# A change to a kernel

A Trainium2 kernel in Tile. Each change is traced through the code before it is run; then its result is given, and at the end why.

## The inputs

From the reference program:

~~~python
D_MODEL = 2048
BATCH = 1
SEQ = 256
DEPTH = 2
HEAD_DIM = 128
ROPE_THETA = 10000.0
BLOCK_Q = 128
EPS = 1e-6
NEG_INF = -1e30
A_HEADS = 8
A_KV_HEADS = 2
IDX_HEADS = 16
IDX_DIM = 128
IDX_TOPK = 256
CONV_CH = 1024
CONV_WIDTH = 31
C_HEADS = 8
N_BRANCH = 3
A_WIDTH = A_HEADS * HEAD_DIM
A_KV_WIDTH = A_KV_HEADS * HEAD_DIM
C_WIDTH = C_HEADS * HEAD_DIM
SPLITS = (A_WIDTH, A_KV_WIDTH, A_KV_WIDTH, A_WIDTH,
          IDX_HEADS * IDX_DIM, IDX_DIM, IDX_HEADS,
          2 * CONV_CH, CONV_CH,
          C_WIDTH, C_WIDTH, C_WIDTH, C_WIDTH,
          N_BRANCH * D_MODEL)
IN_WIDTH = sum(SPLITS)
kernel_name = "hybrid_dsa_conformer_stickbreak_block"
_drawn_inputs = setup_inputs
def setup_inputs(seed: int = 0) -> dict:
    key = jax.random.key(seed)
    ks = jax.random.split(key, 14)
    f32 = jnp.float32
    nrm = lambda k, shape, scale: jax.random.normal(k, shape, f32) * scale
    return {
        "x": nrm(ks[0], (BATCH, SEQ, D_MODEL), 1.0),
        "norm_w": 1.0 + nrm(ks[1], (DEPTH, D_MODEL), 0.02),
        "w_in": nrm(ks[2], (DEPTH, D_MODEL, IN_WIDTH), D_MODEL ** -0.5),
        "conv_w": nrm(ks[3], (DEPTH, CONV_WIDTH, 1, CONV_CH), CONV_WIDTH ** -0.5),
        "conv_b": nrm(ks[4], (DEPTH, CONV_CH), 0.01),
        "conv_ln_w": 1.0 + nrm(ks[5], (DEPTH, CONV_CH), 0.02),
        "conv_ln_b": nrm(ks[6], (DEPTH, CONV_CH), 0.01),
        "w_a_out": nrm(ks[7], (DEPTH, A_WIDTH, D_MODEL), A_WIDTH ** -0.5),
        "w_b_out": nrm(ks[8], (DEPTH, CONV_CH, D_MODEL), CONV_CH ** -0.5),
        "w_c_out": nrm(ks[9], (DEPTH, C_WIDTH, D_MODEL), C_WIDTH ** -0.5),
        "w_out": nrm(ks[10], (DEPTH, D_MODEL, D_MODEL), (2.0 * D_MODEL) ** -0.5),
        "final_norm_w": 1.0 + nrm(ks[11], (D_MODEL,), 0.02),
    }
def setup_inputs(seed=0):
    import zlib
    import numpy as np
    out = dict(_drawn_inputs(seed))
    spreads = {}
    factors = {'norm_w': 4.499, 'conv_b': 8.0, 'conv_ln_w': 8.0, 'conv_ln_b': 8.0, 'final_norm_w': 2.91}
    for name, (base, spread) in spreads.items():
        noise = np.random.default_rng([zlib.crc32(name.encode()), seed]).standard_normal(out[name].shape)
        drawn = base * np.exp(spread * noise) if base else spread * noise
        out[name] = __import__('jax').numpy.asarray(drawn.astype(out[name].dtype))
    for name, factor in factors.items():
        out[name] = (out[name] * factor).astype(out[name].dtype)
    return out
~~~

## The kernel

This version passes the check below. Parts that the changes do not touch are left out, as marked.

~~~python
from contextlib import ExitStack, contextmanager, nullcontext
from functools import partial
import concourse.bass as bass
import concourse.tile as tile
from concourse import mybir
from concourse._compat import with_exitstack
F32 = mybir.dt.float32
F32R = mybir.dt.float32r
AF = mybir.ActivationFunctionType
ALU = mybir.AluOpType
AX = mybir.AxisListType
P = 128
S = 256
NT = S // P
D = 2048
KD = D // P
CW = 1024
KC = CW // P
DEPTH = 2
NH = 8
NIH = 16
TOPK = 64
TAPS = 31
PRE = 2
LATER = 10
URGENT = 10 ** 6
PAD = TAPS - 1
EPS = 1e-6
NEG = -1e30
TAKEN = -3e38
SCALE = float(128 ** -0.5)
WI_SCALE = float(16 ** -0.5 * 128 ** -0.5)
O_QA, O_KA, O_VA, O_ZA = 0, 1024, 1280, 1536
O_QI, O_KI, O_WI = 2560, 4608, 4736
O_UA, O_UG, O_ZB = 4752, 5776, 6800
O_QC, O_KC, O_VC, O_ZC, O_G = 7824, 8848, 9872, 10896, 11920
P_CW, P_CB, P_LW, P_LB, P_END = 0, 248, 256, 264, 272
C_NW, C_ID, C_ONE, C_CB, C_SM, C_UP, C_COS, C_SIN, C_PR = (
    0, 32, 160, 288, 544, 672, 800, 1056, 1312)
C_END = C_PR + DEPTH * P_END
@with_exitstack
def trunk(ctx: ExitStack, tc: tile.TileContext, x, w_in, xt, w_a, w_b, w_c, w_out,
          fnw, consts, out):
    nc = tc.nc
    cp = ctx.enter_context(tc.tile_pool(name="consts", bufs=1))
    wp = ctx.enter_context(tc.tile_pool(name="weights", bufs=1))
    sp = ctx.enter_context(tc.tile_pool(name="slots", bufs=1))
    tp = ctx.enter_context(tc.tile_pool(name="temps", bufs=1))
    dp = ctx.enter_context(tc.tile_pool(name="scratch", bufs=1, space=bass.MemoryType.DRAM))
    ap = ctx.enter_context(tc.tile_pool(name="acc", bufs=2, space=bass.MemoryType.PSUM))
    mp = ctx.enter_context(tc.tile_pool(name="mm", bufs=2, space=bass.MemoryType.PSUM))
    cst = cp.tile([P, C_END], F32, name="cst")
    xin = x.rearrange("(t p) d -> p t d", p=P)
    first = [None]
    def queued():
        return tc.issue_after(first[0].ins) if first[0] is not None else nullcontext()
    x0n = cp.tile([P, C_ID + S], F32, name="x0n")
    idle = tp.tile([P, P], F32, tag="dg", bufs=1, name="idle")
    nc.vector.memset(idle, 0.0)
    eps = cp.tile([P, 1], F32, name="eps")
# ... lines 61 to 64 left out
    upper_r, ones_r = (cp.tile([P, P], F32R, name=n) for n in ("upper_r", "ones_r"))
    def heads(a, n):
        return a.unsqueeze(1).to_broadcast([a.shape[0], n, a.shape[-1]])
    smask2 = heads(cst[:, C_SM:C_SM + P], 2)
# ... lines 69 to 71 left out
    def nm(s):
        uid[0] += 1
        return f"{s}_{uid[0]}"
    def slot(dt=F32):
        return sp.tile([P, KC, S], dt, tag="s8", bufs=12, name=nm("s8"))
    def big():
        return [slot(), slot()]
    def at(b, k):
        return b[k // KC][:, k % KC, :]
    def parts(n, own=()):
        own = list(own)
        return own + [slot(F32R).rearrange("p (k w) t -> p k w t", w=2) for _ in range(n // 4 - len(own))]
    def part(b, i, k, n=1, ts=slice(0, S)):
        return b[k // 4][:, k % 4:k % 4 + n, i, ts]
    def hi(b, k, n=1, ts=slice(0, S)):
        return part(b, 0, k, n, ts)
    def lo(b, k, n=1, ts=slice(0, S)):
        return part(b, 1, k, n, ts)
    def split_at(b, k, n, src, ts=slice(0, S)):
        split(hi(b, k, n, ts), lo(b, k, n, ts), src)
    def mm_tile():
        return mp.tile([P, 1024], F32, tag="mm", name=nm("mm"))
    def acc_tile():
        return ap.tile([P, 2, 512], F32, tag="acc", name=nm("acc"))
    def t4():
        return tp.tile([P, 1024], F32, tag="t4", bufs=4, name=nm("t4"))
    def ev():
        return tp.tile([P, 512], F32, tag="ev", bufs=3, name=nm("ev"))
    def small(w=16, bufs=8):
        return tp.tile([P, w], F32, tag=f"sm{w}", bufs=bufs, name=nm("sm"))
# ... lines 102 to 104 left out
    def advance(e):
        try:
            e[1] = count[0] + next(e[0])
        except StopIteration:
            stages.remove(e)
    pending = []
    @contextmanager
    def behind():
        with tc.high_priority(), tc.issue_after(newest_parts[0].ins), tc.issue_after(newest_parts[1].ins):
            yield
    def step_on(e):
        with behind():
            try:
                e[0] = count[0] + next(e[1])
            except StopIteration:
                pending.remove(e)
    def settle():
        while pending:
            step_on(pending[0])
    def background(mm):
        while pending and pending[0][0] <= count[0]:
            step_on(pending[0])
        for e in stages[:2]:
            if e[1] <= count[0]:
                with tc.issue_after(mm.ins):
                    advance(e)
                break
    def start(gen):
        stages.append([gen, 0])
    def finish():
        while stages:
            advance(stages[0])
    hold = [False]
    def drain(after):
        if hold[0]:
            return
        while waiting and waiting[0][0] <= 0:
            with tc.issue_after(after.ins):
                for f in waiting.pop(0)[1]:
                    f()
            break
        for it in waiting:
            it[0] -= 1
    def flush():
        with tc.issue_after(newest_parts[1].ins):
            while waiting:
                for f in waiting.pop(0)[1]:
                    f()
    newest = [None]
    newest_parts = [None, None]
    def load_unit(w, k0, kn, segs, dst=None):
        n = sum(c for _, c in segs)
        raw = wp.tile([P, kn, n], F32, tag="raw", bufs=4, name=nm("raw"))
        if dst is None:
            dst = (wp.tile([P, kn, n], F32R, tag=t, bufs=3, name=nm(t)) for t in ("wh", "wl"))
# ... lines 160 to 176 left out
    def high(u):
        with tc.high_priority():
            newest_parts[0] = nc.scalar.copy(u[1], u[0])
    def low(u):
        with tc.high_priority():
            newest_parts[1] = sub = nc.vector.tensor_sub(u[2], u[0], u[1].bitcast(F32))
        drain(sub)
    def unit(*args, **kw):
        u = load_unit(*args, **kw)
        high(u)
        low(u)
        return u[1:]
    def mult(o, lhsT, rhs, start, stop):
        newest[0] = nc.tensor.matmul(o, lhsT, rhs, start=start, stop=stop, skip_group_check=True)
        return newest[0]
    def chunk_T(w, c0, n, act, nk):
        acc = acc_tile()
        nf = n // P
# ... lines 195 to 208 left out
    def away(srcs, tmp):
        n = len(srcs)
        tmp = tmp.rearrange("p (t b k i) -> p t b k i", b=4, k=4, i=32)
        z = dp.tile([n, 4, 32, 4, P], F32, tag="z", bufs=4, name=nm("z"))
        with tc.high_priority():
            for t, src in enumerate(srcs):
                nc.vector.transpose(tmp[:, t].rearrange("p b k i -> p k b i"),
                                    src.rearrange("p k (b c) -> p k b c", b=4, c=32))
            for a in range(4):
                nc.gpsimd.dma_start(z[:, :, :, a, :].rearrange("t b c e -> c (t b) e"),
                                    tmp[a * 32:(a + 1) * 32].rearrange("c t b k i -> c (t b) (k i)"))
        return z
    def back(z, y):
        nc.gpsimd.dma_start(y.rearrange("p (t a) k i -> p t (a k i)", a=4), z.rearrange("t b c a e -> (b c) t (a e)"))
    def turned(srcs, use, later=LATER, tmp=None):
        n = len(srcs)
        if tmp is None:
            tmp = tp.tile([P, n * 512], F32, tag="zt", bufs=1, name=nm("zt"))
        z = away([v.rearrange("p (k e) -> p k e", k=4) for v in srcs], tmp)
        def rest():
            y = tp.tile([P, n * 4, 4, 32], F32, tag="zy", bufs=1, name=nm("zy"))
            back(z, y)
            yield later - 2
            yield from use(y)
        pending.append([count[0] + 2, rest()])
    def by_feature(y):
        return y.rearrange("p u k i -> p k u i")
    def blocks(v):
        return v.rearrange("p k (u i) -> p k u i", i=32)
    def chunk_F(w, c0, act, nk, use, later=LATER):
        turned(chunk_N(w, [(c0, 512)], act, nk), use, later)
    def total(acc, dst):
        with tc.high_priority():
            nt = acc.shape[2] // 2
            nc.scalar.copy(dst, acc[:, :, nt:])
            nc.vector.tensor_add(dst, acc[:, :, :nt], dst)
    def summed(acc):
        nf = acc.shape[1]
        v = ev()[:, :nf * acc.shape[2] // 2]
        v3 = v.rearrange("p (f t) -> p f t", f=nf)
        total(acc, v3)
        return v, v3
    def chunk_first(act, units):
# ... lines 252 to 265 left out
        return [acc[:, t, :] for t in range(NT)]
    def token_products(accs, n, w_, act, k0, ku, nk, ts):
        for i, j in ((0, 0), (1, 0), (0, 1)):
            for t, acc in zip(ts, accs):
                for k in range(ku):
                    a = part(act, i, k0 + k, 1, slice(t * P, (t + 1) * P))[:, 0, :]
                    mm = mult(acc[:, :n], a, w_[j][:, k, :], k0 + k == 0 and i == 0 and j == 0,
                              k0 + k == nk - 1 and j == 1)
        return mm
    def token_accs():
        acc = acc_tile()
        return [acc[:, t, :] for t in range(NT)]
    def chunk_N(w, segs, act, nk, ku=2, accs=None, ks=None):
        n = sum(c for _, c in segs)
        if accs is None:
            accs = token_accs()
        for k0 in range(*(ks or (0, nk)), ku):
            background(token_products(accs, n, unit(w, k0, ku, segs), act, k0, ku, nk, range(NT)))
        return accs
    def rsqrt_mean(ssum, n, buf=None):
        w_ = ssum.shape[-1]
        if buf is None:
# ... lines 288 to 297 left out
    def warm_sqrt():
        d = small(1)
        tc.keep_in_program_order(nc.scalar.activation(d, eps, AF.Sqrt))
    def diag_cols(r):
        dg = tp.tile([P, S], F32, tag="dg", bufs=1, name=nm("dg"))
        with tc.high_priority(offset=URGENT):
            for t in range(NT):
                nc.vector.tensor_scalar(dg[:, t * P:(t + 1) * P], ident, r[:, t:t + 1], None, op0=ALU.mult)
        return dg
    def split(h, l, src):
        nc.scalar.copy(h, src)
        nc.vector.tensor_sub(l, src, h.bitcast(F32))
    def pair(n):
        return tuple(tp.tile([P, n], F32R, tag=t, bufs=1, name=nm(t)) for t in ("ph", "pl"))
    def rope_F(dst, y):
        s = t4().rearrange("p (u k i) -> p u k i", k=4, i=32)
        nc.scalar.copy(s[0:64], y[64:128])
        nc.scalar.copy(s[64:128], y[0:64])
        yield 1
        c, d = (v.rearrange("p (u i) -> p u i", i=32).unsqueeze(2).to_broadcast([P, S // 32, 4, 32])
                for v in (cos1, sin1))
        nc.vector.tensor_mul(y, y, c)
        nc.vector.tensor_mul(s, s, d)
        nc.vector.tensor_add(blocks(dst), by_feature(y), by_feature(s))
    def rope(acc, *dsts):
        a, a3 = summed(acc)
        nh, nt = a3.shape[1:]
# ... lines 325 to 341 left out
    def sigmoid_of(y):
        sg = t4().rearrange("p (u k i) -> p u k i", k=4, i=32)
        nc.scalar.activation(sg, y, AF.Sigmoid)
        return sg
    def gate(c0, o, b, w, hx, done=None):
        def use(k, y):
            sg = sigmoid_of(y)
            yield 1
            while done is not None and done.count(k // 4) < NT:
                advance(stages[0])
            nc.vector.tensor_mul(y, y, sg)
            nc.vector.tensor_mul(y, y, blocks(o[:, k:k + 4, :]).rearrange("p k u i -> p u k i"))
            split(blocks(hi(b, k, 4)), blocks(lo(b, k, 4)), by_feature(y))
        for k in range(0, KC, 4):
            chunk_F(w, c0 + k * P, hx, KD, partial(use, k), LATER + 2 if k else LATER - 1)
    def tap(yT, cv, pr, c, q):
        wq = pr[:, P_CW + c * TAPS + q:P_CW + c * TAPS + q + 1]
        o = cv[:, c, :]
        if q == 0:
            nc.vector.tensor_scalar(o, yT[:, c, 0:S], wq, pr[:, P_CB + c:P_CB + c + 1], op0=ALU.mult, op1=ALU.add)
        else:
            nc.vector.scalar_tensor_tensor(o, yT[:, c, q:q + S], wq, o, op0=ALU.mult, op1=ALU.add)
    def x_squares(xc, ssq, q, ts, offset=URGENT):
        n = xc[0].shape[-1]
        sq = ev()
        with tc.high_priority(offset=offset):
            for xt, t in zip(xc, ts):
                nc.scalar.activation(sq[:, :n], xt, AF.Square, accum_out=ssq[:, t, q:q + 1])
    def x_turn(xc, ps=None, k0=0, k1=4):
        if ps is None:
            ps = mm_tile().rearrange("p (k t) -> p k t", t=S)
        for kk in range(k0, k1):
            for i in range(NT):
                nc.tensor.transpose(ps[:, kk, i * P:(i + 1) * P], xc[:, i, kk * P:(kk + 1) * P], ident)
        return ps
    def x_parts(ps, xn, k, nw, n):
        xT, ux = xn
        xs = xT[k // KC][:, k % KC:k % KC + n, :]
        nc.vector.tensor_mul(xs, ps, nw[:, k:k + n].unsqueeze(2).to_broadcast([P, n, S]))
        split_at(ux, k, n, xs)
    def x_parts_F(xn, k, nw, y):
        xT, ux = xn
        xs = xT[k // KC][:, k % KC:k % KC + 4, :]
        nc.vector.tensor_mul(blocks(xs), by_feature(y), nw[:, k:k + 4].unsqueeze(2).unsqueeze(3).to_broadcast([P, 4, S // 32, 32]))
        split_at(ux, k, 4, xs)
        yield 0
    def ssq_total(ssq):
        s = small(2)[:, :ssq.shape[1]]
        with tc.high_priority(offset=URGENT):
            nc.vector.reduce_sum(s, ssq, axis=AX.X)
        return s
    x1 = dp.tile([NT, P, D], F32, name="x1")
    xn = (big(), parts(KD))
    def load_x(k, n=2):
        with tc.high_priority(offset=URGENT), queued():
            first[0] = nc.sync.dma_start(xn[0][k // KC][:, k % KC:k % KC + n, :], xt[:, C_ID + k * S:C_ID + (k + n) * S].rearrange("p (k t) -> p k t", t=S))
# ... lines 398 to 402 left out
    for layer in range(DEPTH):
# ... lines 404 to 407 left out
        hx = parts(KD)
        xT, ux = xn
        rb = tp.tile([P, S], F32, tag="rb", bufs=1, name=nm("rb"))
        seg = [[(O_UG, 512)], [(O_UA, 512)]]
        with tc.manual_schedule(engines={nc.vector.engine}), ExitStack() as order:
            def scale_x(i):
                k = i * 2
                xs = xT[k // KC][:, k % KC:k % KC + 2, :]
                if layer:
                    nc.vector.tensor_mul(xs, xs, heads(rb, 2))
                else:
                    for j in range(2):
                        nc.vector.scalar_tensor_tensor(xs[:, j, :], x_at(k + j), nw[:, k + j:k + j + 1], rb,
                                                       op0=ALU.mult, op1=ALU.mult)
                nc.scalar.copy(hi(hx, k, 2), xs)
            def low_x(i):
                k = i * 2
                xs = xT[k // KC][:, k % KC:k % KC + 2, :]
                nc.vector.tensor_sub(lo(hx, k, 2), xs, hi(hx, k, 2).bitcast(F32))
            def spread(dg):
                rps = mm_tile()
                with tc.high_priority(offset=URGENT), tc.issue_after(newest[0].ins):
                    nc.tensor.matmul(rps[:, :S], ones, dg, start=True, stop=True)
                nc.scalar.copy(rb, rps[:, :S])
            sgs = [ev() for _ in range(2)]
            def follow(k0):
                u = k0 // 2
                if u > 1:
                    scale_x(u - 2)
                if u > 2:
                    low_x(u - 3)
                if u == 4:
                    for t in range(NT):
                        nc.scalar.activation(sgs[t], ga[t], AF.Sigmoid, scale=state["r"][:, t:t + 1])
                root = total_square if layer == 0 else None
                return advance_units(k0)[0], root if u == 0 else (lambda: spread(state["dg"])) if u == 1 else None
            todo = [(k, 2, seg[0]) for k in range(0, KD, 2)] + [(k, 2, seg[1]) for k in range(0, KD, 2)]
            loaded, ready = [], []
            def load(n=1):
                for _ in range(n):
                    if todo:
                        loaded.append(load_unit(w, *todo.pop(0)))
            def convert(n=1):
                for _ in range(n):
                    if loaded:
                        u = loaded.pop(0)
                        high(u)
                        low(u)
                        ready.append(u)
            def advance_units(k0):
                load()
                convert()
                return next_unit(k0), None
            def next_unit(k0):
                _, wh, wl = ready.pop(0)
                return [(k0 + k, (wh[:, k, :], wl[:, k, :])) for k in range(wh.shape[1])]
            state = {}
            def x_at(k):
                return xT[k // KC][:, k % KC, :] if layer or k else x0n[:, C_ID:]
            def x_high(k):
                for j in range(k, k + 2):
                    nc.scalar.activation(hi(ux, j)[:, 0, :], x_at(j), AF.Copy, scale=nw[:, j:j + 1])
            def x_low(k):
                for j in range(k, k + 2):
                    nc.vector.scalar_tensor_tensor(lo(ux, j)[:, 0, :], x_at(j), nw[:, j:j + 1],
                                                   hi(ux, j)[:, 0, :].bitcast(F32), op0=ALU.mult, op1=ALU.subtract)
# ... lines 474 to 491 left out
            def step(k):
                x_high(k)
                high(loaded[0])
                x_low(k)
                low(loaded[0])
                ready.append(loaded.pop(0))
                for q in {4: (0,), 6: (2, 4), 8: (6,), 10: (8,), 12: (10, 12), 14: (14,)}.get(k, ()):
                    x_square(q)
            def total_square():
                ps = mm_tile()
                for t in range(NT):
                    nc.tensor.matmul(ps[:, t:t + 1], state["sum"][:, t * P:(t + 1) * P], ones[:, :1], start=True, stop=True)
                state["r"] = rsqrt_mean(ps[:, :NT], D)
                state["dg"] = diag_cols(state["r"])
# ... lines 506 to 524 left out
                    def between():
                        step(2)
                        load_x(6)
                        load()
# ... lines 529 to 540 left out
            def start_1(k0):
                if k0 == 6:
                    x_parts(x_turn(tail), xn, 12, nw, 4)
                if k0 == 14:
                    state["r"] = rsqrt_mean(ssq_total(ssq), D)
                    state["dg"] = diag_cols(state["r"])
                return advance_units(k0)
# ... lines 548 to 564 left out
        yT = sp.tile([P, KC, S + PAD], F32, tag="yT", bufs=1, name=nm("yT"))
        nc.vector.memset(yT[:, :, 0:PAD], 0.0)
        cv = slot()
        def taps(j, yT=yT, cv=cv, pr=pr):
            ops = []
            for c in range(j * 4, j * 4 + 4, 2):
                for q in range(TAPS):
                    for d in range(2):
                        ops.append(partial(tap, yT, cv, pr, c + d, q))
            while ops:
                n = 1 + (len(waiting) % 3 > 0)
                waiting.append([4, ops[:n]])
                ops = ops[n:]
        def use_u(j, y, yT=yT):
            nc.scalar.copy(blocks(yT[:, j * 4:j * 4 + 4, PAD:]), by_feature(y))
            taps(j)
            yield 0
# ... lines 582 to 596 left out
        qi0 = slot().rearrange("p a b -> p (a b)")
        ks = slot(F32R)
        ki = [ks[:, i:i + 1, :] for i in range(2)]
        hold[0] = True
        def use_i(h, e, y, qi=qi, qi0=qi0):
            nt = S - TOPK
            nc.vector.tensor_add(y[:, 4:6], y[:, 4:6], y[:, 6:8])
# ... lines 604 to 619 left out
        for h in range(0, NIH, 4):
# ... lines 621 to 637 left out
            with tc.high_priority():
                nc.scalar.copy(e, low_)
            turned([acc[:, 0, :], acc[:, 1, :]], partial(use_i, h, e), LATER + 1)
        kiT = sp.tile([P, 1, S], F32, tag="kiT", bufs=1, name=nm("kiT"))
        rope(chunk_T(w, O_KI, P, hx, KD), kiT)
        with tc.high_priority():
            split(*ki, kiT)
        va = [sp.tile([P, NT, 2 * P], F32R, tag=v, bufs=1, name=nm(v)) for v in ("vah", "val")]
        wi = small(NIH, 2)
        wi2 = tp.tile([P, NIH // 2], F32, tag="wi2", bufs=1, name=nm("wi2"))
        a = chunk_N(w, [(O_VA, 256), (O_WI, NIH)], hx, KD)
        for t in range(NT):
            with tc.high_priority():
                split(va[0][:, t, :], va[1][:, t, :], a[t][:, :256])
                ws = a[t][:, 256:256 + NIH]
                if t:
                    nc.scalar.mul(wi, ws, WI_SCALE)
                else:
                    for j in range(2):
                        nc.scalar.mul(wi2[j * TOPK:(j + 1) * TOPK, :],
                                      ws[TOPK:P, :].rearrange("p (i j) -> p i j", j=2)[:, :, j], WI_SCALE)
        kaT = sp.tile([P, 2, S], F32, tag="kaT", bufs=1, name=nm("kaT"))
        rope(chunk_T(w, O_KA, 256, hx, KD), kaT)
        qk = slot(F32R)
        split(qk[:, 0:2, :], qk[:, 2:4, :], kaT)
        bias = {}
        def choose(sc, bs, cb, rows):
            for _ in range(TOPK // 8):
                m8 = small(8)[rows, :]
                nc.vector.max(m8, sc)
                nc.vector.match_replace(sc, m8, sc, TAKEN)
            nc.vector.tensor_scalar(bs, sc, -2e38, NEG, op0=ALU.is_gt, op1=ALU.mult)
            nc.vector.tensor_tensor(bs, bs, cb, op=ALU.min)
        def index_first(qi0=qi0, kiT=kiT, wi2=wi2, bias=bias):
            cb = cst[:, C_CB + P:C_CB + S]
            sc = tp.tile([P, S], F32, tag="sc", bufs=2, name=nm("sc"))[:, :P]
            bs = tp.tile([P, S], F32, tag="bias", bufs=2, name=nm("bias"))
            for g in range(2):
                ps = mm_tile()
                for q in range(4):
                    nc.tensor.matmul(ps[:, q * P:(q + 1) * P], qi0[:, (g * 4 + q) * P:(g * 4 + q + 1) * P], kiT[:, 0, :P],
                                     start=True, stop=True)
                rl = t4()[:, :512]
                nc.scalar.activation(rl, ps[:, :512], AF.Relu)
                for q in range(4):
                    i = g * 4 + q
                    if i == 0:
                        nc.vector.tensor_scalar(sc, rl[:, :P], wi2[:, :1], None, op0=ALU.mult)
                    else:
                        nc.vector.scalar_tensor_tensor(sc, rl[:, q * P:(q + 1) * P], wi2[:, i:i + 1], sc,
                                                       op0=ALU.mult, op1=ALU.add)
                yield 3
            up = slice(TOPK, P)
            nc.scalar.copy(bs[up, :P], sc[:TOPK, :])
            nc.vector.tensor_add(sc[up, :], sc[up, :], bs[up, :P])
            nc.vector.tensor_add(sc[up, :], sc[up, :], cb[up, :])
            choose(sc[up, :], bs[up, :P], cb[up, :], up)
            nc.vector.tensor_copy(bs[:TOPK, :P], cb[:TOPK, :])
            bias[0] = bs
        def index(qi=qi, ki=ki, wi=wi, bias=bias):
            cb = cst[:, C_CB:C_CB + S]
            sc = tp.tile([P, S], F32, tag="sc", bufs=2, name=nm("sc"))
            bs = tp.tile([P, S], F32, tag="bias", bufs=2, name=nm("bias"))
            for g in range(NIH // 4):
                ps = mm_tile()
                for q in range(4):
                    hd = g * 4 + q
                    for n, (i, j) in enumerate(((0, 0), (0, 1), (1, 0))):
                        nc.tensor.matmul(ps[:, q * S:(q + 1) * S], qi[i][:, hd, :], ki[j][:, 0, :],
                                         start=n == 0, stop=n == 2)
                rl = t4()
                nc.scalar.activation(rl, ps, AF.Relu)
                for q in range(4):
                    hd = g * 4 + q
                    nc.vector.scalar_tensor_tensor(sc, rl[:, q * S:(q + 1) * S], wi[:, hd:hd + 1],
                                                   cb if hd == 0 else sc, op0=ALU.mult, op1=ALU.add)
                yield 2
            choose(sc, bs, cb, slice(0, P))
            bias[1] = bs
        settle()
        start(index_first())
        start(index())
        qaT = slot()
        for h in range(0, NH, 4):
            chunk_F(w, O_QA + h * P, hx, KD, partial(rope_F, qaT[:, h:h + 4, :]), LATER - 1)
        hold[0] = False
        qcT = slot()
        def use_q(h, y, qcT=qcT):
            nc.scalar.mul(blocks(qcT[:, h:h + 4, :]), by_feature(y), SCALE)
            yield 0
        chunk_F(w, O_QC, hx, KD, partial(use_q, 0))
        finish()
        attended = []
        def attend(t, c, qaT=qaT, kaT=kaT, qk=qk, va=va, bias=bias, attended=attended):
            n = (t + 1) * P
            ts_ = slice(t * P, (t + 1) * P)
            if t:
                yield 4
                qp = [qk[:, 4 + i * 2:6 + i * 2, :].rearrange("p a (b t) -> p (a b) t", t=P) for i in range(2)]
                with behind():
                    split(*qp, qaT[:, c * 4:c * 4 + 4, ts_])
                yield 2
            ps = mm_tile()
            for q in range(4):
                if t:
                    for m, (i, j) in enumerate(((0, 0), (0, 1), (1, 0))):
                        nc.tensor.matmul(ps[:, q * n:(q + 1) * n], qp[i][:, q, :], qk[:, j * 2 + c, :],
                                         start=m == 0, stop=m == 2)
                else:
                    nc.tensor.matmul(ps[:, q * n:(q + 1) * n], qaT[:, c * 4 + q, ts_], kaT[:, c, :n],
                                     start=True, stop=True)
            lg = t4()
            l3 = lg[:, :4 * n].rearrange("p (h s) -> p h s", h=4)
            nc.vector.scalar_tensor_tensor(l3, ps[:, :4 * n].rearrange("p (h s) -> p h s", h=4), SCALE,
                                           heads(bias[t][:, :n], 4), op0=ALU.mult, op1=ALU.add)
            mx, sm = small(4), small(4)
            nc.vector.tensor_reduce(mx, l3, op=ALU.max, axis=AX.X, negate=True)
            for q in range(4):
                nc.scalar.activation(l3[:, q, :], l3[:, q, :], AF.Exp, bias=mx[:, q:q + 1],
                                     accum_out=sm[:, q:q + 1])
            nc.vector.reciprocal(sm, sm)
            nc.vector.tensor_mul(l3, l3, sm.unsqueeze(2).to_broadcast([P, 4, n]))
            yield 4
            z = away([l3[:, :, s * P:(s + 1) * P] for s in range(t + 1)], t4()[:, :4 * n])
            yield 3
            y = lg[:, :4 * n].rearrange("p (u q i) -> p u q i", q=4, i=32)
            back(z, y)
            yield 7
            ph, pl = pair(1024)
            with behind():
                for s in range(t + 1):
                    split(*(v[:, s * 512:(s + 1) * 512].rearrange("p (q a i) -> p q a i", q=4, a=4) for v in (ph, pl)),
                          by_feature(y[:, s * 4:s * 4 + 4]))
            yield 3
            po = mm_tile()
            for s in range(t + 1):
                for i, (u, v) in enumerate(((va[0], ph), (va[0], pl), (va[1], ph))):
                    nc.tensor.matmul(po[:, :512], u[:, s, c * P:(c + 1) * P], v[:, s * 512:(s + 1) * 512],
                                     start=s == 0 and i == 0, stop=s == t and i == 2)
            nc.scalar.copy(qaT[:, c * 4:c * 4 + 4, ts_], po[:, :512].rearrange("p (h t) -> p h t", h=4))
            attended.append(c)
        for c in range(2):
            for t in range(NT):
                start(attend(t, c))
        chunk_F(w, O_QC + 4 * P, hx, KD, partial(use_q, 4))
        kcT = slot()
        def use_k(h, y, kcT=kcT):
            nc.scalar.copy(blocks(kcT[:, h:h + 4, :]), by_feature(y))
            yield 0
        for h in range(0, NH, 4):
            chunk_F(w, O_KC + h * P, hx, KD, partial(use_k, h))
        ga = parts(KC)
        gate(O_ZA, qaT, ga, w, hx, attended)
        vc = slot()
        vcr = vc.rearrange("p a b -> p (a b)").rearrange("p (t f) -> p t f", t=NT)
        for j in range(2):
            a = chunk_N(w, [(O_VC + j * 512, 512)], hx, KD)
            for t in range(NT):
                with tc.high_priority():
                    nc.scalar.copy(vcr[:, t, j * 512:(j + 1) * 512], a[t])
        finish()
        settle()
        def diag(b):
            return (b[:, :512].rearrange("p (h t) -> p h t", h=2)[:, :, 0:P],
                    b[:, 512:768].rearrange("p (h t) -> p h t", h=2))
        def stick(h0, qcT=qcT, kcT=kcT, vcr=vcr, diag=diag):
            ps = mm_tile()
            for q in range(2):
                nc.tensor.matmul(ps[:, q * S:(q + 1) * S], kcT[:, h0 + q, 0:P], qcT[:, h0 + q, :],
                                 start=True, stop=True)
            for q in range(2):
                nc.tensor.matmul(ps[:, 512 + q * P:512 + (q + 1) * P], kcT[:, h0 + q, P:S],
                                 qcT[:, h0 + q, P:S], start=True, stop=True)
            nk, lb = t4(), t4()
            ab = nc.scalar.activation(nk[:, :768], ps[:, :768], AF.Abs)
            with tc.issue_after(ab.ins):
                nc.scalar.preload_act_table_set("natural_log_exp_and_others")
            nc.scalar.activation(nk[:, :768], nk[:, :768], AF.Exp, scale=-1.0)
            nc.scalar.activation(nk[:, :768], nk[:, :768], AF.Ln, bias=1.0)
            nc.vector.scalar_tensor_tensor(lb[:, :768], ps[:, :768], 0.0, nk[:, :768],
                                           op0=ALU.min, op1=ALU.subtract)
            nc.vector.scalar_tensor_tensor(nk[:, :768], ps[:, :768], 0.0, nk[:, :768],
                                           op0=ALU.max, op1=ALU.add)
            for d in diag(nk):
                nc.vector.tensor_mul(d, d, smask2)
            pr_ = pair(768)
            split(*pr_, nk[:, :768])
            yield 8
            pc = mm_tile()
            for i, v in enumerate(pr_):
                nc.tensor.matmul(pc[:, :512], upper_r, v[:, :512], start=i == 0, stop=False)
            for i, v in enumerate(pr_):
                nc.tensor.matmul(pc[:, :512].rearrange("p (h t) -> p h t", h=2)[:, :, P:S], ones_r,
                                 v[:, 512:768].rearrange("p (h t) -> p h t", h=2), start=False, stop=i == 1)
            for i, v in enumerate(pr_):
                nc.tensor.matmul(pc[:, 512:768], upper_r, v[:, 512:768], start=i == 0, stop=i == 1)
            nc.vector.tensor_sub(lb[:, :768], lb[:, :768], pc[:, :768])
            nc.scalar.activation(lb[:, :768], lb[:, :768], AF.Exp)
            for d in diag(lb):
                nc.vector.tensor_mul(d, d, smask2)
            yield 5
            po = mm_tile()
            for q in range(2):
                vs_ = slice((h0 + q) * P, (h0 + q + 1) * P)
                nc.tensor.matmul(po[:, q * S:(q + 1) * S], vcr[:, 0, vs_], lb[:, q * S:(q + 1) * S],
                                 start=True, stop=False)
                nc.tensor.matmul(po[:, q * S + P:(q + 1) * S], vcr[:, 1, vs_],
                                 lb[:, 512 + q * P:512 + (q + 1) * P], start=False, stop=True)
            nc.scalar.copy(qcT[:, h0:h0 + 2, :], po[:, :512].rearrange("p (h t) -> p h t", h=2))
        for h0 in range(0, NH, 2):
            start(stick(h0))
        def mean_parts(v):
            h, l = pair(S)
            nc.scalar.activation(h, v, AF.Copy, scale=1.0 / CW)
            nc.vector.scalar_tensor_tensor(l, v, 1.0 / CW, h.bitcast(F32), op0=ALU.mult, op1=ALU.subtract)
            return h, l
        def summed_parts(ps, vs):
            for i, v in enumerate(vs):
                nc.tensor.matmul(ps, ones_r, v, start=i == 0, stop=i == 1)
        def conv_norm(cv=cv, pr=pr):
            work = t4()
            red = [work[:, i * S:(i + 1) * S] for i in range(4)]
            sums = red[2:]
            for i in range(2):
                nc.vector.tensor_reduce(red[i], cv[:, i * 4:i * 4 + 4, :].rearrange("p c t -> p t c"), op=ALU.add, axis=AX.X)
            nc.vector.tensor_add(red[0], red[0], red[1])
            vs = mean_parts(red[0])
            yield 3
            ps = mm_tile()
            summed_parts(ps[:, :S], vs)
            for i in range(2):
                cs = cv[:, i * 4:i * 4 + 4, :]
                nc.vector.tensor_sub(cs, cs, heads(ps[:, :S], 4))
                sq = t4()
                nc.scalar.activation(sq.rearrange("p (c t) -> p c t", c=4), cs, AF.Square)
                nc.vector.tensor_reduce(sums[i], sq.rearrange("p (c t) -> p t c", c=4), op=ALU.add, axis=AX.X)
            nc.vector.tensor_add(sums[0], sums[0], sums[1])
            vs = mean_parts(sums[0])
            yield 6
            ps = mm_tile()
            summed_parts(ps[:, :S], vs)
            r = rsqrt_mean(ps[:, :S], 1, t4())
            for i in range(2):
                cs = cv[:, i * 4:i * 4 + 4, :]
                nc.vector.tensor_mul(cs, cs, heads(r, 4))
                sg = t4()
                for c in range(4):
# ... lines 885 to 890 left out
        def use_m(j, y):
            split(blocks(hi(mx, j * 4, 4)), blocks(lo(mx, j * 4, 4)), by_feature(y))
            yield 0
# ... lines 894 to 940 left out
        def residual(c0, n):
            xc = t4()[:, :NT * n].rearrange("p (t d) -> p t d", t=NT)
            if layer == 0:
                nc.sync.dma_start(xc, xin[:, :, c0:c0 + n])
            else:
                nc.sync.dma_start(xc, x1[:, :, c0:c0 + n].rearrange("t p d -> p t d"))
            return xc
# ... lines 948 to 963 left out
        def store_x(xc, c0):
            if not last:
                n = xc.shape[-1]
                nc.scalar.dma_start(x1[:, :, c0:c0 + n].rearrange("t p d -> p t d"), xc)
# ... lines 968 to 1030 left out
def kernel(x, norm_w, w_in, conv_w, conv_b, conv_ln_w, conv_ln_b, w_a_out, w_b_out, w_c_out, w_out,
# ... lines 1032 to 1035 left out
    def col(a, k):
        return np.asarray(a).reshape(DEPTH, k, P).transpose(2, 0, 1)
# ... lines 1038 to 1040 left out
    ins = {
        "x": np.asarray(x).reshape(S, D), "w_in": w_in,
        "xt": np.concatenate([col(norm_w, KD).reshape(P, -1),
                              np.asarray(x).reshape(S, KD, P).transpose(2, 1, 0).reshape(P, -1)], axis=1), "w_a": w_a_out, "w_b": w_b_out, "w_c": w_c_out,
        "w_out": w_out, "fnw": final_norm_w, "consts": _constants(col(norm_w, KD), params),
    }
    nc = _bacc.Bacc("TRN2", target_bir_lowering=False, num_devices=1)
    arrays, args = {}, []
    for name, a in ins.items():
        a = np.ascontiguousarray(a)
        arrays[f"in_{name}_dram"] = a
        args.append(nc.dram_tensor(f"in_{name}_dram", a.shape, mybir.dt.from_np(a.dtype), kind="ExternalInput").ap())
    args.append(nc.dram_tensor("out_0_dram", (S, D), F32, kind="ExternalOutput").ap())
# ... lines 1054 to 1058 left out
~~~

## The check

Each version is built for the chip and then run in the instruction-level simulator with its race detector on. The run must end, and the outputs must be finite and agree with the reference within bounds. A version can fail by a data race, a semaphore race, a deadlock, NaN or inf, wrong values, a read of memory that it has not written, or a refusal by the build. The simulator fills memory that was never written with NaN and refuses most reads of bytes that still belong to an earlier tile. Tile gives a tile its slot at its first write; tiles of one tag take their slots in the order in which the code first writes them, while other ready work may be reordered; a deadlock over slots is found when the kernel is built. The race detector takes semaphore waits and drains, with what follows from them, as order. Queue order serves between TensorE's matmuls and transposes, except in the row-tile case below; on another engine it does not order a compute instruction's write after an earlier compute instruction's read, whatever the distance. It also counts as data races, when nothing orders them, two engines on one PSUM bank and 32-partition quadrant, reads included; two matmuls from different row tiles of one tiling mode into one bank and quadrant; and two Pool instructions in which different Q7 cores both read or both write the same 16 partitions, the cores being counted from each operand's start partition. A wait on an engine's compute instruction covers its earlier compute instructions. Most reads of SBUF or PSUM bytes last written under another tensor's name are refused, padding included.

## Change 1, to the kernel above

~~~diff
--- before.py
+++ after.py
@@ -672,21 +672,19 @@
             cb = cst[:, C_CB + P:C_CB + S]
             sc = tp.tile([P, S], F32, tag="sc", bufs=2, name=nm("sc"))[:, :P]
             bs = tp.tile([P, S], F32, tag="bias", bufs=2, name=nm("bias"))
-            for g in range(2):
-                ps = mm_tile()
-                for q in range(4):
-                    nc.tensor.matmul(ps[:, q * P:(q + 1) * P], qi0[:, (g * 4 + q) * P:(g * 4 + q + 1) * P], kiT[:, 0, :P],
-                                     start=True, stop=True)
-                rl = t4()[:, :512]
-                nc.scalar.activation(rl, ps[:, :512], AF.Relu)
-                for q in range(4):
-                    i = g * 4 + q
-                    if i == 0:
-                        nc.vector.tensor_scalar(sc, rl[:, :P], wi2[:, :1], None, op0=ALU.mult)
-                    else:
-                        nc.vector.scalar_tensor_tensor(sc, rl[:, q * P:(q + 1) * P], wi2[:, i:i + 1], sc,
-                                                       op0=ALU.mult, op1=ALU.add)
-                yield 3
+            ps = mm_tile()
+            for i in range(NIH // 2):
+                nc.tensor.matmul(ps[:, i * P:(i + 1) * P], qi0[:, i * P:(i + 1) * P], kiT[:, 0, :P],
+                                 start=True, stop=True)
+            rl = t4()
+            nc.scalar.activation(rl, ps, AF.Relu)
+            for i in range(NIH // 2):
+                r_ = rl[:, i * P:(i + 1) * P]
+                if i == 0:
+                    nc.vector.tensor_scalar(sc, r_, wi2[:, :1], None, op0=ALU.mult)
+                else:
+                    nc.vector.scalar_tensor_tensor(sc, r_, wi2[:, i:i + 1], sc, op0=ALU.mult, op1=ALU.add)
+            yield 4
             up = slice(TOPK, P)
             nc.scalar.copy(bs[up, :P], sc[:TOPK, :])
             nc.vector.tensor_add(sc[up, :], sc[up, :], bs[up, :P])
@@ -728,57 +726,63 @@
         chunk_F(w, O_QC, hx, KD, partial(use_q, 0))
         finish()
         attended = []
-        def attend(t, c, qaT=qaT, kaT=kaT, qk=qk, va=va, bias=bias, attended=attended):
+        def attend(t, cs, qaT=qaT, kaT=kaT, qk=qk, va=va, bias=bias, attended=attended):
             n = (t + 1) * P
+            nh = 4 * len(cs)
+            blks = [(ci, s) for ci in range(len(cs)) for s in range(t + 1)]
             ts_ = slice(t * P, (t + 1) * P)
             if t:
                 yield 4
                 qp = [qk[:, 4 + i * 2:6 + i * 2, :].rearrange("p a (b t) -> p (a b) t", t=P) for i in range(2)]
                 with behind():
-                    split(*qp, qaT[:, c * 4:c * 4 + 4, ts_])
+                    split(*qp, qaT[:, cs[0] * 4:cs[0] * 4 + 4, ts_])
                 yield 2
             ps = mm_tile()
-            for q in range(4):
+            for q in range(nh):
+                c = cs[q // 4]
                 if t:
                     for m, (i, j) in enumerate(((0, 0), (0, 1), (1, 0))):
                         nc.tensor.matmul(ps[:, q * n:(q + 1) * n], qp[i][:, q, :], qk[:, j * 2 + c, :],
                                          start=m == 0, stop=m == 2)
                 else:
-                    nc.tensor.matmul(ps[:, q * n:(q + 1) * n], qaT[:, c * 4 + q, ts_], kaT[:, c, :n],
+                    nc.tensor.matmul(ps[:, q * n:(q + 1) * n], qaT[:, c * 4 + q % 4, ts_], kaT[:, c, :n],
                                      start=True, stop=True)
             lg = t4()
-            l3 = lg[:, :4 * n].rearrange("p (h s) -> p h s", h=4)
-            nc.vector.scalar_tensor_tensor(l3, ps[:, :4 * n].rearrange("p (h s) -> p h s", h=4), SCALE,
-                                           heads(bias[t][:, :n], 4), op0=ALU.mult, op1=ALU.add)
-            mx, sm = small(4), small(4)
+            l3 = lg.rearrange("p (h s) -> p h s", h=nh)
+            nc.vector.scalar_tensor_tensor(l3, ps.rearrange("p (h s) -> p h s", h=nh), SCALE,
+                                           heads(bias[t][:, :n], nh), op0=ALU.mult, op1=ALU.add)
+            mx, sm = small(nh), small(nh)
             nc.vector.tensor_reduce(mx, l3, op=ALU.max, axis=AX.X, negate=True)
-            for q in range(4):
+            for q in range(nh):
                 nc.scalar.activation(l3[:, q, :], l3[:, q, :], AF.Exp, bias=mx[:, q:q + 1],
                                      accum_out=sm[:, q:q + 1])
             nc.vector.reciprocal(sm, sm)
-            nc.vector.tensor_mul(l3, l3, sm.unsqueeze(2).to_broadcast([P, 4, n]))
+            nc.vector.tensor_mul(l3, l3, sm.unsqueeze(2).to_broadcast([P, nh, n]))
             yield 4
-            z = away([l3[:, :, s * P:(s + 1) * P] for s in range(t + 1)], t4()[:, :4 * n])
+            z = away([l3[:, ci * 4:ci * 4 + 4, s * P:(s + 1) * P] for ci, s in blks], t4())
             yield 3
-            y = lg[:, :4 * n].rearrange("p (u q i) -> p u q i", q=4, i=32)
+            y = lg.rearrange("p (u q i) -> p u q i", q=4, i=32)
             back(z, y)
             yield 7
             ph, pl = pair(1024)
             with behind():
-                for s in range(t + 1):
-                    split(*(v[:, s * 512:(s + 1) * 512].rearrange("p (q a i) -> p q a i", q=4, a=4) for v in (ph, pl)),
-                          by_feature(y[:, s * 4:s * 4 + 4]))
+                for b in range(2):
+                    split(*(v[:, b * 512:(b + 1) * 512].rearrange("p (q a i) -> p q a i", q=4, a=4) for v in (ph, pl)),
+                          by_feature(y[:, b * 4:b * 4 + 4]))
             yield 3
             po = mm_tile()
-            for s in range(t + 1):
+            for b, (ci, s) in enumerate(blks):
+                cols = slice(cs[ci] * P, (cs[ci] + 1) * P)
                 for i, (u, v) in enumerate(((va[0], ph), (va[0], pl), (va[1], ph))):
-                    nc.tensor.matmul(po[:, :512], u[:, s, c * P:(c + 1) * P], v[:, s * 512:(s + 1) * 512],
+                    nc.tensor.matmul(po[:, ci * 512:(ci + 1) * 512], u[:, s, cols], v[:, b * 512:(b + 1) * 512],
                                      start=s == 0 and i == 0, stop=s == t and i == 2)
-            nc.scalar.copy(qaT[:, c * 4:c * 4 + 4, ts_], po[:, :512].rearrange("p (h t) -> p h t", h=4))
-            attended.append(c)
+            for ci, c in enumerate(cs):
+                nc.scalar.copy(qaT[:, c * 4:c * 4 + 4, ts_],
+                               po[:, ci * 512:(ci + 1) * 512].rearrange("p (h t) -> p h t", h=4))
+                attended.append(c)
+        start(attend(0, (0, 1)))
         for c in range(2):
-            for t in range(NT):
-                start(attend(t, c))
+            start(attend(1, (c,)))
         chunk_F(w, O_QC + 4 * P, hx, KD, partial(use_q, 4))
         kcT = slot()
         def use_k(h, y, kcT=kcT):
@@ -801,51 +805,65 @@
             return (b[:, :512].rearrange("p (h t) -> p h t", h=2)[:, :, 0:P],
                     b[:, 512:768].rearrange("p (h t) -> p h t", h=2))
         def stick(h0, qcT=qcT, kcT=kcT, vcr=vcr, diag=diag):
-            ps = mm_tile()
-            for q in range(2):
-                nc.tensor.matmul(ps[:, q * S:(q + 1) * S], kcT[:, h0 + q, 0:P], qcT[:, h0 + q, :],
-                                 start=True, stop=True)
-            for q in range(2):
-                nc.tensor.matmul(ps[:, 512 + q * P:512 + (q + 1) * P], kcT[:, h0 + q, P:S],
-                                 qcT[:, h0 + q, P:S], start=True, stop=True)
-            nk, lb = t4(), t4()
-            ab = nc.scalar.activation(nk[:, :768], ps[:, :768], AF.Abs)
-            with tc.issue_after(ab.ins):
-                nc.scalar.preload_act_table_set("natural_log_exp_and_others")
-            nc.scalar.activation(nk[:, :768], nk[:, :768], AF.Exp, scale=-1.0)
-            nc.scalar.activation(nk[:, :768], nk[:, :768], AF.Ln, bias=1.0)
-            nc.vector.scalar_tensor_tensor(lb[:, :768], ps[:, :768], 0.0, nk[:, :768],
-                                           op0=ALU.min, op1=ALU.subtract)
-            nc.vector.scalar_tensor_tensor(nk[:, :768], ps[:, :768], 0.0, nk[:, :768],
-                                           op0=ALU.max, op1=ALU.add)
-            for d in diag(nk):
-                nc.vector.tensor_mul(d, d, smask2)
+            pss = [mm_tile() for _ in range(2)]
+            for g, ps in enumerate(pss):
+                for q in range(2):
+                    h = h0 + g * 2 + q
+                    nc.tensor.matmul(ps[:, q * S:(q + 1) * S], kcT[:, h, 0:P], qcT[:, h, :], start=True, stop=True)
+                for q in range(2):
+                    h = h0 + g * 2 + q
+                    nc.tensor.matmul(ps[:, 512 + q * P:512 + (q + 1) * P], kcT[:, h, P:S], qcT[:, h, P:S],
+                                     start=True, stop=True)
+            pairs = []
+            for ps in pss:
+                nk, lb = t4(), t4()
+                ab = nc.scalar.activation(nk[:, :768], ps[:, :768], AF.Abs)
+                with tc.issue_after(ab.ins):
+                    nc.scalar.preload_act_table_set("natural_log_exp_and_others")
+                nc.scalar.activation(nk[:, :768], nk[:, :768], AF.Exp, scale=-1.0)
+                nc.scalar.activation(nk[:, :768], nk[:, :768], AF.Ln, bias=1.0)
+                nc.vector.scalar_tensor_tensor(lb[:, :768], ps[:, :768], 0.0, nk[:, :768],
+                                               op0=ALU.min, op1=ALU.subtract)
+                nc.vector.scalar_tensor_tensor(nk[:, :768], ps[:, :768], 0.0, nk[:, :768],
+                                               op0=ALU.max, op1=ALU.add)
+                for d in diag(nk):
+                    nc.vector.tensor_mul(d, d, smask2)
+                pairs.append((nk, lb))
             pr_ = pair(768)
-            split(*pr_, nk[:, :768])
-            yield 8
-            pc = mm_tile()
-            for i, v in enumerate(pr_):
-                nc.tensor.matmul(pc[:, :512], upper_r, v[:, :512], start=i == 0, stop=False)
-            for i, v in enumerate(pr_):
-                nc.tensor.matmul(pc[:, :512].rearrange("p (h t) -> p h t", h=2)[:, :, P:S], ones_r,
-                                 v[:, 512:768].rearrange("p (h t) -> p h t", h=2), start=False, stop=i == 1)
-            for i, v in enumerate(pr_):
-                nc.tensor.matmul(pc[:, 512:768], upper_r, v[:, 512:768], start=i == 0, stop=i == 1)
-            nc.vector.tensor_sub(lb[:, :768], lb[:, :768], pc[:, :768])
-            nc.scalar.activation(lb[:, :768], lb[:, :768], AF.Exp)
-            for d in diag(lb):
-                nc.vector.tensor_mul(d, d, smask2)
+            split(*pr_, pairs[0][0][:, :768])
+            yield 9
+            for nk, lb in pairs:
+                if nk is not pairs[0][0]:
+                    pr_ = pair(768)
+                    split(*pr_, nk[:, :768])
+                    yield 3
+                pc = mm_tile()
+                for i, v in enumerate(pr_):
+                    nc.tensor.matmul(pc[:, :512], upper_r, v[:, :512], start=i == 0, stop=False)
+                for i, v in enumerate(pr_):
+                    nc.tensor.matmul(pc[:, :512].rearrange("p (h t) -> p h t", h=2)[:, :, P:S], ones_r,
+                                     v[:, 512:768].rearrange("p (h t) -> p h t", h=2), start=False, stop=i == 1)
+                for i, v in enumerate(pr_):
+                    nc.tensor.matmul(pc[:, 512:768], upper_r, v[:, 512:768], start=i == 0, stop=i == 1)
+                nc.vector.tensor_sub(lb[:, :768], lb[:, :768], pc[:, :768])
+                nc.scalar.activation(lb[:, :768], lb[:, :768], AF.Exp)
+                for d in diag(lb):
+                    nc.vector.tensor_mul(d, d, smask2)
             yield 5
             po = mm_tile()
-            for q in range(2):
+            for q in range(4):
+                lb, o = pairs[q // 2][1], q % 2
                 vs_ = slice((h0 + q) * P, (h0 + q + 1) * P)
-                nc.tensor.matmul(po[:, q * S:(q + 1) * S], vcr[:, 0, vs_], lb[:, q * S:(q + 1) * S],
+                nc.tensor.matmul(po[:, q * S:(q + 1) * S], vcr[:, 0, vs_], lb[:, o * S:(o + 1) * S],
                                  start=True, stop=False)
                 nc.tensor.matmul(po[:, q * S + P:(q + 1) * S], vcr[:, 1, vs_],
-                                 lb[:, 512 + q * P:512 + (q + 1) * P], start=False, stop=True)
-            nc.scalar.copy(qcT[:, h0:h0 + 2, :], po[:, :512].rearrange("p (h t) -> p h t", h=2))
-        for h0 in range(0, NH, 2):
-            start(stick(h0))
+                                 lb[:, 512 + o * P:512 + (o + 1) * P], start=False, stop=True)
+            nc.scalar.copy(qcT[:, h0:h0 + 4, :], po.rearrange("p (h t) -> p h t", h=4))
+            yield 2
+        def sticks(stick=stick):
+            for h0 in range(0, NH, 4):
+                yield from stick(h0)
+        start(sticks())
         def mean_parts(v):
             h, l = pair(S)
             nc.scalar.activation(h, v, AF.Copy, scale=1.0 / CW)
~~~

### Trace

1. Hunks in order.
 - `index_first`: two loops over g become one. One `ps` [P,1024] (tag mm, two banks), one `rl` [P,1024] (tag t4), eight matmuls, one Relu, and `yield 4` in place of two `yield 3`.
 - `attend(t, cs)`: t=0 handles both KV groups at once (nh=8, n=128); t=1 keeps one group (nh=4, n=256). Tags mm, t4, sm8/sm4, z, ph, pl. Starts are now (0,(0,1)), (1,(0,)), (1,(1,)).
 - `stick(h0)`: four heads, two `ps` tiles, four t4 tiles in `pairs`, two successive `pair(768)`, two `pc`, one full-width `po`, a last `yield 2`. One generator `sticks()` replaces four stages.

2. `index_first`. Is the index arithmetic the same? i=0 reads `qi0[:, 0:128]`, i=4 reads 512:640, and i=7 reads 896:1024; formerly (g=1,q=0) was also 512:640. Scale column `wi2[:, i:i+1]` also matches. `ps` columns 0:512 lie in bank 0 and 512:1024 in bank 1, so no 128-wide output crosses a bank. Each group is single-shot with start=True. The PSUM page says `first_mm` clears bits and leaves data, so packing is harmless. Relu over both banks has the form that `index` uses. Values agree.

3. `attend` at t=0. `blks`=[(0,0),(1,0)]. Logits: q=0 gives c=0, head 0; q=5 gives c=1, and `c * 4 + q % 4` = 5; q=7 gives 7. Output columns are q*128, the last being 896:1024. `l3` is [P,8,128], and `heads(bias[0][:, :128], 8)` matches. `mx`, `sm` have width 8 under tag sm8, with bufs 8 as `choose` has; shapes agree.
   `away` receives `l3[:, 0:4, 0:128]` and `l3[:, 4:8, 0:128]`, two sources of 512 into a 1024 tile. `y` has 8 u-entries; block b takes `y[:, b*4:b*4+4]`. `po` block 0 goes to 0:512 with `va[.][:, 0, 0:128]`, and block 1 to 512:1024 with columns 128:256. start = (s==0 and i==0) is true for each ci, and each ci has its own bank, so neither clear disturbs the other.

4. `attend` at t=1. `blks`=[(0,0),(0,1)], so `l3[:, 0:4, 0:128]` and `[128:256]` match the old list. `po` uses ci=0 only; start comes at s=0, stop at s=1. `attended` gets 0 and 1 from t=0 and one of each from t=1, so `done.count(k // 4) < NT` is satisfiable.

5. `qk[:, 4:8]` is shared by both t=1 stages. Could `attend(1,(1,))` overwrite it before `attend(1,(0,))` is traced to read it? `background` advances only `stages[:2]`. Taking c as the first count, attend(0) runs near c, c+4, c+7, c+14, c+17. attend(1,(0,)) runs at c+1, splits at c+5 and reads at about c+7. The third stage is not in `stages[:2]` before attend(0) ends near c+17. The write is traced after the read, and Tile tracks that dependence.

6. `stick` arithmetic. h0=0: g=0 has heads 0,1 and g=1 heads 2,3; for h0=4, g=1 has 6,7. `po`: q=2 uses `pairs[1]`, o=0, columns 512:768; q=3 uses o=1, columns 768:1024. In each bank a head's start matmul clears bits, and its own second matmul adds at once on the upper 128 columns before the next head's start. On TensorE the PSUM page gives matmuls in program order. `qcT[:, h0:h0+4]` is read by the first matmuls and overwritten last, with other heads untouched. Finite and correct, provided that the build can schedule it.

7. Slots inside `stick` alone. mm has bufs=2: `pss` takes both, and they free after the vector reads of step one; `pc`, `pc`, `po` follow one by one. t4 has bufs=4: nk0, lb0, nk1, lb1 take all four. nk0 is last read in `split(*pr_, pairs[0][0][:, :768])`, so its slot frees. lb0, nk1 and lb1 survive `yield 9`. The second pair is written after the first `pc` matmuls are traced. Alone, the generator does not block itself.

8. Now the neighbour. Formerly stages[:2] held two sticks, and `conv_norm`, defined next, could join only when stick 4 or so had ended. Now `sticks()` is one stage, so the next stage started has the second place from the beginning. `conv_norm` uses the same three tags. Its start call is in the left-out lines 894 to 940, so its exact time is not visible.

9. Trips, if it is started next to `sticks()`. Count c: sticks step one writes `pr_` (ph, pl; bufs=1), due c+9. About c+1: conv_norm step one allocates `work` (t4, fits into nk0's slot) and `mean_parts(red[0])`, which writes the next ph/pl; `yield 3`. About c+4: conv_norm step two allocates `ps = mm_tile()`, reads that ph/pl, then allocates `sq = t4()`. About c+9: sticks step two allocates `pc` and reads the first `pr_`.
   Can this be scheduled? conv's ph needs the slot of `pr_`, which frees after the `pc` matmuls. `pc` is a tile of tag mm, traced after conv's `ps`, so it is first written after it. conv's `ps` is written by matmuls that read conv's ph. That is a cycle: ph waits for `pc`, `pc` waits for `ps`, and `ps` waits for ph.

10. A second cycle. At c+4 t4 holds `work`, lb0, nk1, lb1, and `sq` needs one. nk1 frees after the second `split`, into a ph tile that follows conv's `mean_parts(sums[0])` in tag order; that one depends on `sq`. lb0 and lb1 free after `po`, which needs the same split. Reordering other ready work does not help, since the order of first writes within a tag is fixed.
   Did the old version have it? Old sticks ran in twos: steps near 0,8,13 and 1,9,14, then about 14,22,27 and 15,23,28. conv_norm entered after the fourth stick ended, and each stick kept only lb after step one. Neither cycle existed.

11. How much depends on the unseen start? If conv_norm began at about c+8, its `ps` would come after `pc`, and the cycle would open. A start within roughly the first five counts after sticks' first step closes it. Other t4 users such as `sigmoid_of` need one slot and keep no ph, so they only wait.

12. Weighing. `index_first` and `attend` close on values and slots. The four live t4 tiles and the `yield 9` with ph/pl held, next to `conv_norm` in the second stage, are the one fault found. It would be found at the build as a slot deadlock, before any value is computed. It is conditional on the hidden start line, so a pass stays possible. The forecast is a deadlock.

Verdict before the run: it deadlocks (chance of passing: 36 in 100).

### Result

The version read memory that it had not written, or went out of bounds.

~~~text
RuntimeError: Attempt to read data for sbuf tensor s8_322_1929 (id: 309) accessed memory that's potentially conflicting with
  - s8_2_85 (line 76, id: 13)
~~~

## Trying a fix

The message refuses a read of `s8_322_1929`, a tile of tag s8, in bytes still belonging to `s8_2_85`. The tile is likely `qaT`, assuming one count per unit. Let E be the count when its second `chunk_F` (heads 4 to 7) queues its turn. With `LATER - 1`, `rest` reads back at E+2, `rope_F` begins at E+9, and after `yield 1` it writes `qaT[:, 4:8, :]` at E+10. The `O_QC` chunk covers eight counts, and `finish()` leaves `pending` alone. So `start(attend(0, (0, 1)))` is first advanced at E+9, and its `range(nh)` loop reads heads 4 to 7 one count too early. The old first stage read heads 0 to 3 only. A repair must trace those writes first; `settle()` does so whatever the counts, unlike a longer yield.

~~~diff
--- before.py
+++ after.py
@@ -726,4 +726,5 @@
         chunk_F(w, O_QC, hx, KD, partial(use_q, 0))
         finish()
+        settle()
         attended = []
         def attend(t, cs, qaT=qaT, kaT=kaT, qk=qk, va=va, bias=bias, attended=attended):
~~~

`settle()` traces both queued turns, the last of `qaT` and the first half of `qcT`, before any `attend` stage exists, so every head read at t=0 has a traced writer that Tile waits for. The single `zy` slot is taken in the same order as before. The run got past the build, so the predicted slot deadlock did not arise, and the sticks still begin after their own settle. The left-out lines and a hidden later fault remain risks; a pass is likely. Chance of passing: 84 in 100.

The patched version passed the check.

The pass bears out that the reads of `qaT` ran ahead of its deferred writes. It confirms neither that `s8_322_1929` is `qaT` nor one count per unit, a guess at left-out lines that `settle()` does not need. The patch cures the fault and keeps the merged stages, though it was not run on a chip. It gives up the delay between `O_QC` and its turn, which t=0 does not read. Waiting inside `attend` until that write is traced would also serve.

## Why change 1 failed

A stage may read only what code already traced has written; nothing reorders a read behind a writer traced later. `finish()` advances only `stages`, so it does not protect a reader of `pending` work. Before the change the group 1 stages came later in `stages`, which left time for that write. By the code's order a chip would also compute logits from stale bytes (not run).

The trace in hindsight. Step 3 stopped short. It checked "q=5 gives c=1, and `c * 4 + q % 4` = 5" as an index and never asked who had written head 5 by then. Step 5 set attend(0) "near c" and followed only `qk`. The printed `pending.append([count[0] + 2, rest()])`, `yield later - 2`, the `yield 1` in `rope_F` and the lone `chunk_F(w, O_QC, ...)` of eight units were there to be counted against it.

Steps 9 and 10 supposed that `conv_norm` enters early beside `sticks()`. The message refutes a build deadlock, since the run reached a simulated read, and the patched version passes with `sticks()` unchanged. Step 11 had named the condition, yet step 12 ranked the deadlock first.

Step 12's "`index_first` and `attend` close on values and slots" is false for `attend`: it repeats the miss of step 3.

To carry over. When a change makes a step read more of a buffer filled by deferred generators, or read it sooner, count for each part so read whether its write is traced before that read, as well as whether its index is right.
